# A change to a kernel

A Trainium2 kernel in raw Bass. Each change is traced through the code before it is run; then its result is given, and at the end why.

## The inputs

From the reference program:

~~~python
D_MODEL = 1024
BATCH = 1
SEQ = 1024
DEPTH = 2
DEC_BATCH = 8
DEC_SEQ = 1
PAST_LEN = 1024
PAGE_SIZE = 128
S5_WIDTH = D_MODEL // 2
S5_GROUP = 16
S5_GROUPS = S5_WIDTH // S5_GROUP
S5_STATE = 64
MLSTM_WIDTH = D_MODEL - S5_WIDTH
MLSTM_HEAD_DIM = 128
MLSTM_HEADS = MLSTM_WIDTH // MLSTM_HEAD_DIM
MLSTM_CHUNK = 64
ATT_HEAD_DIM = 128
ATT_HEADS = D_MODEL // ATT_HEAD_DIM
ATT_KV_HEADS = 2
ATT_GROUP = ATT_HEADS // ATT_KV_HEADS
ATT_WIDTH = ATT_HEADS * ATT_HEAD_DIM
IDX_HEADS = 8
IDX_DIM = 64
TOPK_MAX = 256
Q_BLOCK = 128
D_FF = 4 * D_MODEL
EPS = 1e-6
IN0_SIZES = (S5_WIDTH, MLSTM_WIDTH, MLSTM_WIDTH, MLSTM_WIDTH, MLSTM_WIDTH, MLSTM_HEADS, MLSTM_HEADS)
IN1_SIZES = (ATT_WIDTH, ATT_KV_HEADS * ATT_HEAD_DIM, ATT_KV_HEADS * ATT_HEAD_DIM, IDX_HEADS * IDX_DIM, IDX_DIM, IDX_HEADS)
IN0_WIDTH = sum(IN0_SIZES)
IN1_WIDTH = sum(IN1_SIZES)
kernel_name = "hybrid_s5_mlstm_dsa_decoder_step"
~~~

The reference program's inputs, by name, type and shape:

~~~text
x_prompt: float32 [1, 1024, 1024]
x_sample: float32 [8, 1, 1024]
state_s5_re: float32 [8, 32, 64]
state_s5_im: float32 [8, 32, 64]
state_mlstm_c: float32 [8, 4, 128, 128]
state_mlstm_n: float32 [8, 4, 128]
state_mlstm_m: float32 [8, 4]
cache_k: float32 [80, 128, 2, 128]
cache_v: float32 [80, 128, 2, 128]
cache_kidx: float32 [80, 128, 64]
page_table: int32 [8, 8]
norm_mix: float32 [2, 1024]
norm_mlp: float32 [2, 1024]
norm_final: float32 [1024]
w_in0: float32 [1024, 2568]
s5_lam_re: float32 [32, 64]
s5_lam_im: float32 [32, 64]
s5_log_dt: float32 [32]
s5_b_re: float32 [32, 64, 16]
s5_b_im: float32 [32, 64, 16]
s5_c_re: float32 [32, 16, 64]
s5_c_im: float32 [32, 16, 64]
s5_d: float32 [512]
w_glu: float32 [512, 512]
b_glu: float32 [512]
b_igate: float32 [4]
b_fgate: float32 [4]
w_out0: float32 [1024, 1024]
w_in1: float32 [1024, 2120]
w_out1: float32 [1024, 1024]
w_up: float32 [2, 1024, 4096]
w_down: float32 [2, 4096, 1024]
~~~

## The kernel

This version passes the check below. Parts that the changes do not touch are left out, as marked.

~~~python
import math
from contextlib import ExitStack
import concourse.bass as bass
import concourse.mybir as mybir
F32 = mybir.dt.float32
F32R = mybir.dt.float32r
I32 = mybir.dt.int32
ALU = mybir.AluOpType
ACT = mybir.ActivationFunctionType
AX_X = mybir.AxisListType.X
P = 128
D = 1024
KT = D // P
T = 1024
B = 8
N = T + B
CHUNKS = 3
CH = N // CHUNKS
TB = T // P
# ... lines 20 to 32 left out
DH = 128
MC = 128
NMC = T // MC
AH = 8
KVH = 2
AG = AH // KVH
# ... lines 39 to 48 left out
        self.sem = ctx.enter_context(nc.semaphore(name))
        self.base = 0
    def at(self, n):
        return n + self.base
    def passed(self, n):
        self.base += n
class Tiles:
    pass
class Machine:
    def __init__(self, ctx, nc, ins, outs):
        self.nc, self.ctx = nc, ctx
        self.ins, self.outs = ins, outs
        def sb(name, shape, dt=F32):
            return ctx.enter_context(nc.sbuf_tensor(name, shape, dt))
# ... lines 63 to 66 left out
        self.mark = sb("mark", [P, 4])
        self.ident = sb("ident", [P, P])
# ... lines 69 to 75 left out
        self.ps_pair = [ctx.enter_context(nc.psum_tensor(f"ps{b}", [P, 1024], F32)) for b in range(4)]
        self.ps = [self.ps_pair[b // 2][:, (b % 2) * 512:(b % 2) * 512 + 512] for b in range(8)]
# ... lines 78 to 99 left out
        self.pe_a = signal("pe_a")
        self.pe_b = signal("pe_b")
        self.pe_c = signal("pe_c")
        self.pe_d = signal("pe_d")
        self.act_a = signal("act_a")
        self.act_b = signal("act_b")
        self.act_c = signal("act_c")
        self.act_d = signal("act_d")
        self.dve_a = signal("dve_a")
        self.dve_b = signal("dve_b")
        self.dve_c = signal("dve_c")
# ... lines 111 to 137 left out
    def tile(self, stack, name, shape, side="left"):
        return stack.enter_context(self.nc.sbuf_tensor(f"{name}{self.layer}", shape, F32, side=side))
def place_wide(m, name="proj"):
    m.proj = m.tile(m.right, name, [P, 20, N], side="right")
# ... lines 142 to 169 left out
def place_mixer(m):
    m.left.close()
    m.normed = m.tile(m.mixed, "normed", [P, KT, N])
# ... lines 173 to 205 left out
        def _(sp):
            src = m.ins["x_prompt"].rearrange("b (t p) f -> p (b t) f", p=P)
            sp.dma_start(x_tok[:, 0:4, :], src[:, 0:4, :]).then_inc(m.dma_a.sem, 16)
            sp.dma_start(x_tok[:, 4:8, :], src[:, 4:8, :]).then_inc(m.dma_b.sem, 16)
            sp.dma_start(x_smp, m.ins["x_sample"].rearrange("b o f -> (b o) f")).then_inc(m.dma_c.sem, 16)
        @block.gpsimd
        def _(pool):
            nc.gpsimd.memset(m.ident[:], 0.0)
            nc.gpsimd.memset(m.ones[:], 1.0)
            nc.gpsimd.memset(m.eps[:], EPS)
            pool.drain()
            nc.gpsimd.affine_select(out=m.ident[:], in_=m.ident[:], compare_op=ALU.not_equal, fill=1.0,
                                    base=0, pattern=[[-1, P]], channel_multiplier=1).then_inc(m.consts_set.sem, 1)
# ... lines 219 to 249 left out
        def _(dve):
            nc.vector.memset(m.inv_rms[:, 0:1], 0.0).then_inc(m.set_free.sem, 2)
            nc.vector.memset(m.inv_rms[:, 1:2], 0.0).then_inc(m.unit_done.sem, 2)
            nc.vector.memset(m.inv_rms[:, 2:3], 0.0).then_inc(m.w_split.sem, 2)
            for k in range(KT):
                dve.wait_ge(m.pe_a.sem, m.pe_a.at(k + 1))
                nc.vector.tensor_copy(m.resid[:, k, 0:512], m.ps[3 * (k % 2)][:]).then_inc(m.evac_b.sem, 1)
            dve.wait_ge(m.pe_b.sem, m.pe_b.at(1))
            nc.vector.tensor_copy(m.vecs[:], m.ps[6][:, 0:48])
# ... lines 259 to 268 left out
def load_unit(sp, m, slot, j, src, raw=None):
# ... lines 270 to 272 left out
def flat(ap):
    return ap.rearrange("p a n -> p (a n)")
def parts(ap):
    return ap.bitcast(F32R)
def split_unit(pool, m, slot, j, raw=None):
# ... lines 278 to 292 left out
def unit_matmuls(pe, m, slot, j, x_hi, x_lo, ready=None):
# ... lines 294 to 299 left out
        last = product_parts(m.nc, banks, m.w_hi[:, slot, k, :], m.w_lo[:, slot, k, :], x_hi[:, k], x_lo[:, k],
                             k == 0, k == KT - 1)
# ... lines 302 to 327 left out
        ins = nc.vector.tensor_scalar(m.inv_rms[:, token_cols(c)], m.ps[6 + c % 2][:, 0:CH], 1.0 / D, EPS, ALU.mult, ALU.add)
# ... lines 329 to 360 left out
        self.flat = tile.rearrange("p a n -> p (a n)")
        self.at = 0
    def take(self, *shape, parts=P):
        n = math.prod(shape)
        ap = self.flat[0:parts, self.at:self.at + n]
        self.at += n
        assert self.at <= self.flat.shape[1], self.at
        names = "abcd"[:len(shape)]
        spec = " ".join(names)
        return ap if len(shape) == 1 else ap.rearrange(f"p ({spec}) -> p {spec}", **dict(zip(names[1:], shape[1:])))
# ... lines 371 to 379 left out
    at = a.at
# ... lines 381 to 418 left out
    at = {}
# ... lines 420 to 427 left out
    for b, slot in enumerate(((11, 6), (12, 1), (12, 6), (13, 3), (15, 5), (16, 0), (16, 4), (17, 1))):
        put(*slot, "swap_in", b)
    for b, slot in enumerate(((12, 3), (13, 0), (13, 5), (14, 0), (16, 2), (16, 7), (17, 4), (17, 7))):
        put(*slot, "swap_out", b)
    for i, slot in enumerate(((14, 4), (14, 6), (15, 0), (15, 1), (15, 2), (17, 2), (17, 5), (17, 6), (18, 1), (18, 4),
                              (18, 6))):
# ... lines 434 to 438 left out
    for slot in sorted(at):
        order += at[slot]
    return at, order, {task: n for n, task in enumerate(order)}
def phase_in0(m):
# ... lines 443 to 470 left out
    with nc.Block() as block:
# ... lines 472 to 497 left out
        def _(sp):
            def load(u):
                load_unit(sp, m, u % 2, u // 2, w_in[:, :, u * P:u * P + P])
# ... lines 501 to 1031 left out
    for slot, q in enumerate(m.side_free):
        q.passed(len([n for n in range(len(side_order) - 1) if n % 2 == slot]))
# ... lines 1034 to 1037 left out
def phase_s5_glu(m):
# ... lines 1039 to 1046 left out
    with nc.Block() as block:
        @block.sync
        def _(sp):
            for k in range(4):
                load = (m.dma_c, m.dma_d, m.dma_e, m.dma_f)[k]
                sp.dma_start(y[:, k], m.y_dram[k * P:(k + 1) * P]).then_inc(load.sem, 16)
                sp.dma_start(u[:, k], m.s5_dram[k * P:(k + 1) * P]).then_inc(load.sem, 16)
            sp.dma_start(w_glu, m.ins["w_glu"].rearrange("(k p) n -> p k n", p=P)).then_inc(m.dma_b.sem, 16)
        @block.vector
        def _(dve):
            V = nc.vector
            for k in range(4):
                load = (m.dma_c, m.dma_d, m.dma_e, m.dma_f)[k]
# ... lines 1060 to 1079 left out
        def _(act):
            for k in range(4):
                act.wait_ge(m.dve_a.sem, m.dve_a.at(k + 1))
                nc.scalar.activation(inner[:, k], inner[:, k], ACT.Tanh, scale=math.sqrt(2 / math.pi)).then_inc(m.act_a.sem, 1)
            for o in range(4):
                act.wait_ge(m.pe_a.sem, m.pe_a.at(o + 1))
                for c in range(CHUNKS):
                    last = nc.scalar.activation(gated[:, o, token_cols(c)], m.ps[3 * (o % 2) + c][:, 0:CH], ACT.Sigmoid,
                                                bias=m.b_glu[:, o:o + 1])
                last.then_inc(m.act_b.sem, 1)
# ... lines 1090 to 1103 left out
    for load in (m.dma_c, m.dma_d, m.dma_e, m.dma_f):
# ... lines 1105 to 1110 left out
    s.ig, s.lf, s.b, s.mx, s.a, s.tmp, s.mask = (a.take(N, parts=MH) for _ in range(7))
    s.sel = a.take(MH, P, parts=MH)
    s.bias = a.take(2, parts=MH)
# ... lines 1114 to 1162 left out
        def _(pool):
            nc.gpsimd.memset(s.sel, 0.0)
            nc.gpsimd.memset(s.pack, 0.0).then_inc(m.pool_b.sem, 1)
            nc.gpsimd.memset(s.mask[:, 0:T], 1.0)
            pool.drain()
            nc.gpsimd.memset(s.mask[:, 0:T:MC], 0.0)
            nc.gpsimd.affine_select(out=s.sel, in_=s.sel, compare_op=ALU.not_equal, fill=1.0, base=0,
                                    pattern=[[-1, MH], [0, P]], channel_multiplier=1).then_inc(m.pool_a.sem, 1)
# ... lines 1171 to 1230 left out
        def _(pe):
            pe.wait_ge(m.act_c.sem, m.act_c.at(1))
            for c in range(NMC):
                nc.tensor.transpose(m.ps[c // 4][:, (c % 4) * P:(c % 4) * P + P], s.pack[:, c * MC:(c + 1) * MC], m.ident[:])
            for h in range(MH):
                nc.tensor.matmul(m.ps[2][:, NMC * h:NMC * h + NMC], s.sel[:, h], s.decay_row, start=True, stop=True)
                last = nc.tensor.matmul(m.ps[3][:, 3 * B * h:3 * B * h + 3 * B], s.sel[:, h],
                                        s.rows_s.rearrange("p q b -> p (q b)"), start=True, stop=True)
            last.then_inc(m.pe_a.sem, 1)
# ... lines 1240 to 1243 left out
def phase_ml_chunks(m):
# ... lines 1245 to 1247 left out
    ps_a, ps_s, ps_k, ps_v = m.ps[0], m.ps[1], m.ps[2], m.ps[3]
    W = DH + 1
    heads = lambda bank: bank[:].rearrange("p (h t) -> p h t", h=MH)
    with nc.Block() as block:
        @block.sync
        def _(sp):
            def stage(c, slot, first):
                if not first:
                    sp.wait_ge(m.dve_e.sem, m.dve_e.at(c - 1))
                load = m.dma_b if slot else m.dma_a
# ... lines 1258 to 1269 left out
        def _(pe):
            def scores(c, slot, first):
                load = m.dma_b if slot else m.dma_a
# ... lines 1273 to 1286 left out
            def combine(c, slot, first):
# ... lines 1288 to 1298 left out
                last.then_inc(m.pe_b.sem, 1)
            def turn(c):
                pe.wait_ge(m.dve_c.sem, m.dve_c.at(c + 1))
                for h in range(MH):
                    last = nc.tensor.transpose(m.ps[4 + h][:, W:W + DH], s.h_tok[:, h], m.ident[:])
                last.then_inc(m.pe_c.sem, 1)
# ... lines 1305 to 1318 left out
            nc.tensor.transpose(ps_a[0:MH, 0:P], s.c_state[:, :, DH], m.ident[:]).then_inc(m.pe_d.sem, 1)
        @block.scalar
        def _(act):
            def chunk(c, first):
# ... lines 1323 to 1330 left out
                if not first:
                    act.wait_ge(m.pe_b.sem, m.pe_b.at(c))
# ... lines 1333 to 1337 left out
                last.then_inc(m.act_b.sem, 1)
                act.wait_ge(m.pe_b.sem, m.pe_b.at(c + 1))
# ... lines 1340 to 1343 left out
                last.then_inc(m.act_c.sem, 1)
# ... lines 1345 to 1347 left out
            act.wait_ge(m.pe_d.sem, m.pe_d.at(1))
            nc.scalar.copy(s.n_rows[0:MH, 0], ps_a[0:MH, 0:P]).then_inc(m.act_d.sem, 1)
        @block.gpsimd
        def _(pool):
            nc.gpsimd.memset(s.c_state, 0.0)
            nc.gpsimd.memset(s.v_ext, 1.0).then_inc(m.pool_b.sem, 1)
            for c in range(NMC):
                pool.wait_ge(m.act_a.sem, m.act_a.at(c + 1))
                nc.gpsimd.affine_select(out=s.decays, in_=s.decays, compare_op=ALU.is_ge, fill=0.0, base=0,
                                        pattern=[[0, MH], [1, MC]], channel_multiplier=-1).then_inc(m.pool_a.sem, 1)
        @block.vector
        def _(dve):
            V = nc.vector
            def chunk(c, slot, first):
                dve.wait_ge(m.pe_a.sem, m.pe_a.at(c + 1))
                dve.wait_ge(m.pool_a.sem, m.pool_a.at(c + 1))
                if not first:
                    dve.wait_ge(m.pe_b.sem, m.pe_b.at(c))
                V.scalar_tensor_tensor(s.probs, heads(ps_s), scale, s.decays, ALU.mult, ALU.mult).then_inc(m.dve_a.sem, 1)
                dve.wait_ge(m.act_c.sem, m.act_c.at(c + 1))
# ... lines 1368 to 1385 left out
                if not first:
                    dve.wait_ge(m.pe_c.sem, m.pe_c.at(c))
                V.tensor_tensor(s.h_tok, s.num[:, :, 0:DH], s.den[:, 0].unsqueeze(2).to_broadcast([P, MH, DH]),
                                ALU.mult).then_inc(m.dve_c.sem, 1)
                dve.wait_ge(m.pe_c.sem, m.pe_c.at(c + 1))
# ... lines 1391 to 1407 left out
def phase_ml_samples(m):
# ... lines 1409 to 1414 left out
    v_tok = c.take(MH, DH, parts=B)
    v_one = [c.take(MH, DH, parts=B) for _ in range(2)]
    q, k, v, o = (s.tail[:, 4 * i:4 * i + 4] for i in range(4))
    flat = lambda x: x.rearrange("p h v -> p (h v)")
    with nc.Block() as block:
        @block.sync
        def _(sp):
            sp.dma_start(s.n_rows[0:B * MH, 0], m.ins["state_mlstm_n"].rearrange("b h k -> (b h) k")).then_inc(m.dma_c.sem, 16)
            def load(b, slot, first):
                if not first:
                    sp.wait_ge(m.act_a.sem, m.act_a.at(b - 1))
                sem = m.dma_b if slot else m.dma_a
                sp.dma_start(c_old[slot], m.ins["state_mlstm_c"][bass.ds(b, 1)].rearrange("b h k v -> k (b h) v")
                             ).then_inc(sem.sem, 16)
# ... lines 1429 to 1433 left out
            sp.wait_ge(m.act_b.sem, m.act_b.at(1))
# ... lines 1435 to 1437 left out
        def _(pe):
# ... lines 1439 to 1442 left out
            nc.tensor.transpose(m.ps[1][:, 0:B * MH], s.n_rows[0:B * MH, 0], m.ident[0:B * MH, 0:B * MH]).then_inc(m.pe_a.sem, 1)
            pe.wait_ge(m.dve_b.sem, m.dve_b.at(1))
            nc.tensor.transpose(m.ps[2][0:B * MH, 0:P], s.nt.rearrange("p b h -> p (b h)"), m.ident[:])
            nc.tensor.matmul(m.ps[3][:, 0:MH * B], m.ones[:], s.prod.rearrange("p h b -> p (h b)"),
                             start=True, stop=True).then_inc(m.pe_b.sem, 1)
            def spread(b, slot, first):
                pe.wait_ge(m.dve_a.sem, m.dve_a.at(b + 1))
                if not first:
                    pe.wait_ge(m.dve_c.sem, m.dve_c.at(b - 1))
                nc.tensor.matmul(m.ps[4 + slot][:], m.ones[0:B, :], flat(v_one[slot]), start=True, stop=True
                                 ).then_inc(m.pe_c.sem, 1)
            def apply(b, slot):
                pe.wait_ge(m.dve_c.sem, m.dve_c.at(b + 1))
# ... lines 1456 to 1458 left out
                last.then_inc(m.pe_d.sem, 1)
# ... lines 1460 to 1469 left out
        def _(act):
            def decayed(b, slot):
# ... lines 1472 to 1477 left out
                act.wait_ge(m.dve_c.sem, m.dve_c.at(b + 1))
                out = m.dma_h if slot else m.dma_g
                act.dma_start(m.outs["s_c"][bass.ds(b, 1)].rearrange("b h k v -> k (b h) v"), c_new[slot]).then_inc(out.sem, 16)
# ... lines 1481 to 1485 left out
            act.wait_ge(m.pe_b.sem, m.pe_b.at(1))
            nc.scalar.copy(s.n_rows[0:B * MH, 1], m.ps[2][0:B * MH, 0:P]).then_inc(m.act_b.sem, 1)
        @block.vector
        def _(dve):
# ... lines 1490 to 1500 left out
            dve.wait_ge(m.pe_b.sem, m.pe_b.at(1))
# ... lines 1502 to 1509 left out
            def alone(b, slot):
                V.tensor_scalar(v_one[slot], v_tok, m.ident[0:B, bass.ds(b, 1)], None, ALU.mult).then_inc(m.dve_a.sem, 1)
            def update(b, slot, last_pair):
                dve.wait_ge(m.pe_c.sem, m.pe_c.at(b + 1))
# ... lines 1514 to 1517 left out
                last.then_inc(m.dve_c.sem, 1)
                if not last_pair:
                    alone(b + 2, slot)
                    out = m.dma_h if slot else m.dma_g
                    dve.wait_ge(m.pe_d.sem, m.pe_d.at(b + 1))
# ... lines 1523 to 1531 left out
            dve.wait_ge(m.pe_d.sem, m.pe_d.at(B))
# ... lines 1533 to 1544 left out
def phase_out(m, w_name):
# ... lines 1546 to 1549 left out
    with nc.Block() as block:
        @block.scalar
        def _(act):
            for k in range(KT):
                nc.scalar.copy(parts(x_hi[:, k]), m.normed[:, k]).then_inc(m.tiles_ready.sem, 1)
        @block.sync
        def _(sp):
            for slot in range(2):
                load_unit(sp, m, slot, 0, w[:, :, slot * P:slot * P + P])
            sp.wait_ge(m.w_loaded0.sem, m.w_loaded0.at(16))
            sp.dma_start(m.resid[:, 0:KT // 2], m.spill[:, 0:KT // 2]).then_inc(m.x_back.sem, 16)
            sp.dma_start(m.resid[:, KT // 2:], m.spill[:, KT // 2:]).then_inc(m.dma_a.sem, 16)
            with sp.Fori(1, KT // 2) as j:
                for slot in range(2):
                    load_unit(sp, m, slot, j, w[:, :, bass.ds((j * 2 + slot) * P, P)])
        @block.gpsimd
        def _(pool):
            with pool.Fori(0, KT // 2) as j:
                for slot in range(2):
                    split_unit(pool, m, slot, j)
        @block.tensor
        def _(pe):
            unit_matmuls(pe, m, 0, 0, x_hi, x_lo, ready=norm_ready(pe, m))
            unit_matmuls(pe, m, 1, 0, x_hi, x_lo)
            with pe.Fori(1, KT // 2) as j:
                for slot in range(2):
                    unit_matmuls(pe, m, slot, j, x_hi, x_lo)
        @block.vector
        def _(dve):
            for k in range(KT):
                dve.wait_ge(m.tiles_ready.sem, m.tiles_ready.at(k + 1))
                nc.vector.tensor_tensor(parts(x_lo[:, k]), m.normed[:, k], x_hi[:, k], ALU.subtract
                                        ).then_inc(m.lo_ready.sem, 1)
            for half, back in enumerate((m.x_back, m.dma_a)):
                dve.wait_ge(back.sem, back.at(16))
                with dve.Fori(half * KT // 4, (half + 1) * KT // 4) as j:
                    for slot in range(2):
                        add_unit(dve, m, slot, j * 2 + slot, j * 2 + slot)
# ... lines 1588 to 1597 left out
        last = nc.vector.tensor_tensor(x, m.ps[3 * slot + c][:, 0:CH], x, ALU.add)
    last.then_inc(m.set_free.sem, 1)
def phase_mlp(m, layer):
# ... lines 1601 to 1605 left out
    with nc.Block() as block:
        @block.gpsimd
        def _(pool):
            with pool.Fori(0, FF_GROUPS * KT) as j:
                for slot in range(2):
                    split_unit(pool, m, slot, j)
        @block.sync
        def _(sp):
            with sp.Fori(0, FF_GROUPS) as g:
                with sp.Fori(0, KT // 2) as j:
                    for slot in range(2):
                        load_unit(sp, m, slot, g * KT + j, w_up[:, :, bass.ds(g * D + (j * 2 + slot) * P, P)])
                with sp.Fori(0, KT // 2) as j:
                    for slot in range(2):
                        load_unit(sp, m, slot, g * KT + KT // 2 + j,
                                  w_down[:, bass.ds(g, 1), :, bass.ds((j * 2 + slot) * P, P)].rearrange("p a k n -> p (a k) n"))
        @block.tensor
        def _(pe):
# ... lines 1624 to 1631 left out
            def rest(g):
                with pe.Fori(1, KT // 2) as j:
                    up(g, j)
                down(g, 0, 0, True)
                down(g, 0, 1, False)
                with pe.Fori(1, KT // 2) as j:
                    for slot in range(2):
                        down(g, j, slot, False)
# ... lines 1640 to 1645 left out
        def _(act):
            norm_act(act, m, m.g_mlp[layer])
            norm_root(act, m)
            with act.Fori(0, FF_GROUPS * KT // 2) as i:
                for slot in range(2):
# ... lines 1651 to 1655 left out
                    nc.scalar.copy(parts(x), m.relu[slot]).then_inc(m.act_a.sem, 1)
        @block.vector
        def _(dve):
            norm_dve(dve, m, m.g_mlp[layer])
            dve.wait_ge(m.inv_done.sem, m.inv_done.at(1))
            def low_part(g, j, slot):
                u = j * 2 + slot
                dve.wait_ge(m.act_a.sem, m.act_a.at(g * KT + u + 1))
                nc.vector.tensor_tensor(flat(parts(m.h_lo[:, bass.ds(u, 1), :])), m.relu[slot],
                                        flat(m.h_hi[:, bass.ds(u, 1), :]), ALU.subtract).then_inc(m.dve_b.sem, 1)
            def rectify(g, j, slot, first=False):
# ... lines 1667 to 1675 left out
                nc.vector.memset(m.mark[:], 0.0).then_inc(m.set_free.sem, 1)
# ... lines 1677 to 1696 left out
def phase_final(m):
# ... lines 1698 to 1703 left out
    st = m.proj[:, 5, 0:4]
    n_out = TB + 1
    with nc.Block() as block:
# ... lines 1707 to 1719 left out
        def _(pe):
            for t in range(n_out):
                n = P if t < TB else B
                if t >= 2:
                    pe.wait_ge(m.dve_b.sem, m.dve_b.at(t - 1))
                for k in range(KT):
                    last = nc.tensor.transpose(m.ps[2 * (t % 2) + k // 4][0:n, (k % 4) * P:(k % 4 + 1) * P],
                                               m.resid[:, k, t * P:t * P + n], m.ident[:])
                last.then_inc(m.pe_a.sem, 1)
        @block.scalar
        def _(act):
            for t in range(n_out):
# ... lines 1732 to 1741 left out
                nc.scalar.activation(st[0:n, 3:4], st[0:n, 2:3], ACT.Sqrt).then_inc(m.act_b.sem, 1)
        @block.vector
        def _(dve):
            V = nc.vector
            for t in range(n_out):
# ... lines 1747 to 1752 left out
                V.reciprocal(st[0:n, 2:3], st[0:n, 2:3]).then_inc(m.dve_a.sem, 1)
# ... lines 1754 to 1758 left out
                dve.wait_ge(m.act_b.sem, m.act_b.at(t + 1))
# ... lines 1760 to 1769 left out
QT, KT1, VT1, QIT, KI, KI2 = 0, 8, 10, 12, 16, 17
# ... lines 1771 to 1775 left out
    s.v_tok = c.take(TB, KVH * DH)
    s.score = [c.take(score_width(i)) for i in range(TB)]
# ... lines 1778 to 1797 left out
    s.before = x.take(B, PAGES, parts=SB)
# ... lines 1799 to 1826 left out
        def _(pool):
            for slot in range(2):
                split_unit(pool, m, slot, 0, m.raw_first)
            pool.wait_ge(m.dma_a.sem, m.dma_a.at(16))
            split(pool, m, m.last_raw, m.last_hi[:], m.last_lo[:]).then_inc(m.pool_a.sem, 1)
            with pool.Fori(1, units // 2) as j:
                for slot in range(2):
                    split_unit(pool, m, slot, j)
# ... lines 1835 to 1861 left out
        def _(act):
            norm_act(act, m, m.g_mix[1])
            norm_root(act, m)
# ... lines 1865 to 1886 left out
def phase_rows(m):
# ... lines 1888 to 1896 left out
    with nc.Block() as block:
        @block.tensor
        def _(pe):
            for t in range(n_blocks):
# ... lines 1901 to 1907 left out
                nc.tensor.transpose(m.ps[4 + t % 2][0:n, 0:IDIM + IH], x[0:IDIM + IH, KI, cols],
                                    m.ident[0:IDIM + IH, 0:IDIM + IH]).then_inc(m.pe_a.sem, 1)
        @block.vector
        def _(dve):
# ... lines 1912 to 1920 left out
            V.tensor_copy(smp[:, 2 * KVH * DH:], m.ps[4][0:B, 0:IDIM]).then_inc(m.dve_b.sem, 1)
# ... lines 1922 to 1931 left out
        def _(act):
            for t in range(TB):
                act.wait_ge(m.pe_a.sem, m.pe_a.at(t + 1))
                nc.scalar.copy(s.v_tok[:, t], m.ps[2 * (t % 2) + 1][:, 0:KVH * DH]).then_inc(m.act_a.sem, 1)
            act.wait_ge(m.pe_a.sem, m.pe_a.at(n_blocks))
            nc.scalar.copy(smp[:, KVH * DH:2 * KVH * DH], m.ps[1][0:B, 0:KVH * DH]).then_inc(m.act_b.sem, 1)
# ... lines 1938 to 1958 left out
        def _(sp):
            sp.dma_start(s.table, m.ins["page_table"].rearrange("(a b) j -> a (b j)", a=1)).then_inc(m.dma_a.sem, 16)
            sp.wait_ge(m.dve_a.sem, m.dve_a.at(TB))
            sp.dma_start(m.outs["p_k"].rearrange("b (t p) h d -> p (b t) (h d)", p=P), k_rows).then_inc(m.stored.sem, 16)
            sp.dma_start(m.outs["p_kidx"].rearrange("b (t p) d -> p (b t) d", p=P), ki_rows).then_inc(m.stored.sem, 16)
            sp.wait_ge(m.act_a.sem, m.act_a.at(TB))
            sp.dma_start(m.outs["p_v"].rearrange("b (t p) h d -> p (b t) (h d)", p=P), s.v_tok).then_inc(m.stored.sem, 16)
            sp.wait_ge(m.dve_b.sem, m.dve_b.at(1))
            sp.wait_ge(m.act_b.sem, m.act_b.at(1))
# ... lines 1968 to 1970 left out
            sp.dma_start(m.outs["s_kidx"].rearrange("b a d -> (b a) d"), smp[:, 2 * KVH * DH:]).then_inc(m.stored.sem, 16)
# ... lines 1972 to 1980 left out
def phase_index(m):
# ... lines 1982 to 1992 left out
    first, gap = 3, 5
    with nc.Block() as block:
        @block.sync
        def _(sp):
            for b in range(B):
                for j in range(PAGES):
                    page = sp.value_load(s.table[0:1, b * PAGES + j:b * PAGES + j + 1], min_val=0, max_val=last_page)
                    sp.dma_start(pages[b][:, j], m.ins["cache_kidx"][bass.ds(page, 1)].rearrange("a p d -> p (a d)")
                                 ).then_inc(m.page_in[b].sem, 16)
        @block.tensor
        def _(pe):
# ... lines 2004 to 2014 left out
            def weights_and_new():
                pe.wait_ge(m.dve_b.sem, m.dve_b.at(1))
                nc.tensor.matmul(turned[:, 0:SB], m.ones[0:IH, :], s.w_row.rearrange("p b h -> p (b h)"), start=True, stop=True)
                nc.tensor.matmul(turned[:, SB:2 * SB], m.ones[0:IDIM, :], s.qk_new.rearrange("p b h -> p (b h)"),
                                 start=True, stop=True).then_inc(m.pe_b.sem, 1)
            def turn_keys(b):
                pe.wait_ge(m.page_in[b].sem, m.page_in[b].at(16 * PAGES))
                if b == 0:
                    pe.wait_ge(m.dve_c.sem, m.dve_c.at(1))
# ... lines 2024 to 2028 left out
                last.then_inc(m.pe_c.sem, 1)
            def key_logits(b):
# ... lines 2031 to 2035 left out
                last.then_inc(m.pe_d.sem, 1)
# ... lines 2037 to 2045 left out
            nc.tensor.transpose(turned[0:SB, 0:PAGE], s.tok_score.rearrange("p b j -> p (b j)"), m.ident[:]
                                ).then_inc(m.pe_b.sem, 1)
        @block.scalar
        def _(act):
            for n, (i, h) in enumerate(steps):
                act.wait_ge(m.pe_a.sem, m.pe_a.at(n + 1))
                if n >= 2:
                    act.wait_ge(m.dve_a.sem, m.dve_a.at(n - 1))
                w = score_width(i)
                for c in range(0, w, 512):
                    e = min(w, c + 512)
                    last = nc.scalar.activation(rect[n % 2][:, c:e], m.ps[2 * (n % 3) + c // 512][:, 0:e - c], ACT.Relu)
                last.then_inc(m.act_a.sem, 1)
        @block.vector
        def _(dve):
# ... lines 2061 to 2066 left out
            def weights_and_new():
                dve.wait_ge(m.pe_b.sem, m.pe_b.at(1))
                V.tensor_copy(s.w_all.rearrange("p b h -> p (b h)"), turned[:, 0:SB])
                V.tensor_copy(s.new_idx.rearrange("p b h -> p (b h)"), turned[:, SB:2 * SB]).then_inc(m.dve_c.sem, 1)
# ... lines 2071 to 2083 left out
            def keep_keys(b):
                dve.wait_ge(m.pe_c.sem, m.pe_c.at(b + 1))
# ... lines 2086 to 2100 left out
            dve.wait_ge(m.pe_d.sem, m.pe_d.at(B))
# ... lines 2102 to 2108 left out
            dve.wait_ge(m.pe_b.sem, m.pe_b.at(2))
            V.tensor_copy(s.page_score[:, 0:PAGE], turned[0:SB, 0:PAGE])
        @block.gpsimd
        def _(pool):
            for i in range(2, TB):
                pool.wait_ge(m.dve_a.sem, m.dve_a.at(IH * (i - 1)))
                diag = s.score[i][:, i * P:(i + 1) * P]
                nc.gpsimd.affine_select(out=diag, in_=diag, compare_op=ALU.is_ge, fill=NEG, base=0,
                                        pattern=[[-1, P]], channel_multiplier=1)
# ... lines 2118 to 2127 left out
def phase_topk(m):
# ... lines 2129 to 2132 left out
    by_act = (3, 4, 5)
# ... lines 2134 to 2144 left out
    with nc.Block() as block:
        @block.sync
        def _(sp):
            for b in range(B):
                for j in range(PAGES):
                    page = sp.value_load(s.table[0:1, b * PAGES + j:b * PAGES + j + 1], min_val=0, max_val=n_pages - 1)
                    if j == 0 and b >= 2:
                        sp.wait_ge(m.pe_b.sem, m.pe_b.at(KVH * (b - 1)))
                    sp.dma_start(k_pages[b % 2][:, j], m.ins["cache_k"][bass.ds(page, 1)].rearrange("a p h d -> p (a h d)")
                                 ).then_inc(m.page_in[b].sem, 16)
        @block.tensor
        def _(pe):
            def turn_keys(t):
# ... lines 2158 to 2160 left out
                if t >= 2:
                    pe.wait_ge(m.dve_c.sem, m.dve_c.at(t - 1))
                    pe.wait_ge(m.act_b.sem, m.act_b.at(t - 1))
# ... lines 2164 to 2166 left out
                last.then_inc(m.pe_b.sem, 1)
            def key_logits(t):
                b, g = tasks[t]
                pe.wait_ge(m.dve_c.sem, m.dve_c.at(t + 1))
                pe.wait_ge(m.act_b.sem, m.act_b.at(t + 1))
                for j in range(PAGES):
                    at = (j * B + b) * AH + g * AG
                    last = nc.tensor.matmul(s_bank[:, at:at + AG], keys_t[t % 2][:, j], s.q_s[:, b, g * AG:(g + 1) * AG],
                                            start=True, stop=True)
                last.then_inc(m.pe_c.sem, 1)
# ... lines 2177 to 2192 left out
            nc.tensor.transpose(news[:, SB:2 * SB], s.page_score[:, 0:PAGE], m.ident[0:SB, 0:SB])
            nc.tensor.matmul(news[:, 2 * SB:2 * SB + B], m.ones[0:SB, :], s.last_val, start=True, stop=True
                             ).then_inc(m.pe_d.sem, 1)
        @block.scalar
        def _(act):
            def four(i, first):
                for quarter in range(4):
                    act.wait_ge(m.dve_a.sem, m.dve_a.at(i * 4 + quarter + 1))
                    for mark, (n, x, rows) in zip(marks, sets):
                        if n in by_act:
                            last = nc.scalar.activation(mark, x, ACT.Sign, bias=s.cand[:, n:n + 1], scale=-1.0,
                                                        accum_out=s.cnt[:, n:n + 1])
                    last.then_inc(m.act_a.sem, 1)
                    if quarter % 2:
                        slot = quarter // 2
                        act.wait_ge(m.pe_b.sem, m.pe_b.at(i * 2 + slot + 1))
                        if not first:
                            act.wait_ge(m.pe_c.sem, m.pe_c.at(i * 2 + slot - 1))
                        nc.scalar.copy(keys_t[slot][:, 4:8].rearrange("p j k -> p (j k)"), m.ps[2 * slot + 1][:]
                                       ).then_inc(m.act_b.sem, 1)
            four(0, True)
            with act.Fori(1, 8) as i:
                four(i, False)
        @block.vector
        def _(dve):
# ... lines 2218 to 2222 left out
            for g in range(KVH):
                ins = V.tensor_tensor(s.new_logit[:, :, g * AG:(g + 1) * AG], s.q_s[:, :, g * AG:(g + 1) * AG],
                                      m.proj[:, KT1 + g, T:N].unsqueeze(2).to_broadcast([P, B, AG]), ALU.mult)
# ... lines 2226 to 2228 left out
            for i, x, n in sets:
                w = x.shape[1] if i else PAGES * x.shape[1]
                V.memset(s.limit[:, i:i + 1], w - 2 * TOPK + 0.5 if i in by_act else w - TOPK + 0.5)
            V.drain()
            def search(step):
# ... lines 2234 to 2241 left out
                for mark, (i, x, n) in zip(marks, sets):
                    if i not in by_act:
                        V.tensor_scalar(mark[0:n], x, s.cand[0:n, i:i + 1], 0.0, ALU.is_lt, ALU.add,
# ... lines 2245 to 2250 left out
                V.tensor_tensor(s.need[:, 1:TB], s.cnt[:, 1:TB], s.limit[:, 1:TB], ALU.subtract)
# ... lines 2252 to 2262 left out
            def four(i, first):
                for quarter in range(4):
                    search(i * 4 + quarter)
                    if quarter % 2:
                        slot = quarter // 2
                        dve.wait_ge(m.pe_b.sem, m.pe_b.at(i * 2 + slot + 1))
                        if not first:
                            dve.wait_ge(m.pe_c.sem, m.pe_c.at(i * 2 + slot - 1))
                        V.tensor_copy(keys_t[slot][:, 0:4].rearrange("p j k -> p (j k)"), m.ps[2 * slot][:]
                                      ).then_inc(m.dve_c.sem, 1)
            four(0, True)
            with dve.Fori(1, 8) as i:
# ... lines 2275 to 2283 left out
            for mark, (i, x, n) in zip(marks, sets):
                if i in by_act:
                    w = x.shape[1]
                    tau = s.tau[:, i:i + 1]
                    V.tensor_scalar(mark, x, tau, 0.0, ALU.is_gt, ALU.add, accum_out=s.cnt[:, i:i + 1])
                    V.tensor_scalar(junk[:, 0:w], x, tau, -3e38, ALU.is_le, ALU.mult)
# ... lines 2290 to 2320 left out
                V.scalar_tensor_tensor(rank[0:n, 0:w], rank[0:n, 0:w], need, equal[0:n, 0:w], ALU.is_le, ALU.mult)
                V.drain()
                V.tensor_tensor(rank[0:n, 0:w], rank[0:n, 0:w], junk[0:n, 0:w], ALU.add)
                V.drain()
                V.tensor_scalar(x, rank[0:n, 0:w], -NEG, NEG, ALU.mult, ALU.add)
                V.drain()
                if i == 0:
                    V.tensor_scalar(s.last_val, s.last_row, x[:, PAGE:PAGE + 1], None, ALU.mult).then_inc(m.dve_e.sem, 1)
            dve.wait_ge(m.pe_d.sem, m.pe_d.at(1))
            V.tensor_copy(s.mask_t.rearrange("p b j -> p (b j)"), news[:, SB:2 * SB])
            V.tensor_copy(s.mask_new, news[:, 2 * SB:2 * SB + B])
            V.tensor_copy(s.new_logit.rearrange("p b h -> p (b h)"), news[:, 0:SB])
            dve.wait_ge(m.pe_c.sem, m.pe_c.at(2 * B))
            V.drain()
            V.tensor_tensor(s.s_logit, s_bank[:].rearrange("p (j b h) -> p j b h", j=PAGES, b=B),
                            s.mask_t.rearrange("p b j -> p j b").unsqueeze(3).to_broadcast([P, PAGES, B, AH]), ALU.add)
            V.tensor_tensor(s.new_logit, s.new_logit, s.mask_new.unsqueeze(2).to_broadcast([P, B, AH]), ALU.add)
    for q in (m.dve_a, m.act_a):
        q.passed(32)
    for q in (m.dve_b, m.pe_a):
        q.passed(33)
    for q in (m.pe_b, m.pe_c, m.dve_c, m.act_b):
        q.passed(2 * B)
    for q in (m.dve_d, m.dve_e, m.pe_d):
        q.passed(1)
    for q in m.page_in:
        q.passed(16 * PAGES)
def phase_attend(m):
    nc = m.nc
# ... lines 2350 to 2512 stand in the diff
    scale = DH ** -0.5
    r = Carver(m.resid[:])
    c = Carver(m.hidden[:])
    v_pages = [t.take(PAGES, KVH * DH) for _ in range(4) for t in (r, c)]
    BH = B * AH
    n_pages = m.ins["cache_v"].shape[0]
    small, o_bank = m.ps[0], m.ps[2]
    flat3 = lambda t: t.rearrange("p b h -> p (b h)")
    flat4 = s.s_logit.rearrange("p j b h -> p (j b h)")
    by_j = s.s_logit.rearrange("p j b h -> p j (b h)")
    def load_values(queue, b):
        for j in range(PAGES):
            page = queue.value_load(s.table[0:1, b * PAGES + j:b * PAGES + j + 1], min_val=0, max_val=n_pages - 1)
            queue.dma_start(v_pages[b][:, j], m.ins["cache_v"][bass.ds(page, 1)].rearrange("a p h d -> p (a h d)")
                            ).then_inc(m.page_in[b].sem, 16)
    with nc.Block() as block:
        @block.sync
        def _(sp):
            for b in range(0, B, 2):
                load_values(sp, b)
        @block.vector
        def _(dve):
            V = nc.vector
            V.tensor_reduce(flat3(s.top), s.s_logit.rearrange("p j b h -> p (b h) j"), AX_X, ALU.max).then_inc(m.dve_a.sem, 1)
            dve.wait_ge(m.pe_a.sem, m.pe_a.at(1))
            V.reduce_max(s.top_t[:, 0:1], small[0:BH, 0:P], AX_X)
            V.drain()
            V.tensor_scalar(s.top_d, m.ident[0:BH, 0:BH], s.top_t[:, 0:1], None, ALU.mult).then_inc(m.dve_a.sem, 1)
            dve.wait_ge(m.pe_a.sem, m.pe_a.at(2))
# ... lines 2542 to 2552 left out
            V.tensor_tensor(by_j, by_j, flat3(s.total).unsqueeze(1).to_broadcast([P, PAGES, BH]), ALU.mult).then_inc(m.dve_c.sem, 1)
            V.tensor_tensor(s.new_p, s.new_p, s.total, ALU.mult)
            V.drain()
            for g in range(KVH):
                heads = slice(g * AG, (g + 1) * AG)
                V.tensor_tensor(s.new_p[:, :, heads], s.new_p[:, :, heads],
                                m.proj[:, VT1 + g, T:N].unsqueeze(2).to_broadcast([P, B, AG]), ALU.mult)
            V.drain()
            dve.wait_ge(m.pe_b.sem, m.pe_b.at(B))
            V.tensor_tensor(m.normed[:, :, T:N], o_bank[:, 0:BH].rearrange("p (b h) -> p h b", b=B),
                            s.new_p.rearrange("p b h -> p h b"), ALU.add)
        @block.scalar
        def _(act):
            load_values(act, 1)
            act.wait_ge(m.dve_b.sem, m.dve_b.at(1))
            nc.scalar.activation(flat4, flat4, ACT.Exp, scale=scale)
            nc.scalar.activation(flat3(s.new_p), flat3(s.new_p), ACT.Exp, scale=scale).then_inc(m.act_a.sem, 1)
            for b in range(3, B, 2):
                load_values(act, b)
        @block.tensor
        def _(pe):
            pe.wait_ge(m.dve_a.sem, m.dve_a.at(1))
            nc.tensor.transpose(small[0:BH, 0:P], flat3(s.top), m.ident[:]).then_inc(m.pe_a.sem, 1)
# ... lines 2576 to 2579 left out
            pe.wait_ge(m.dve_c.sem, m.dve_c.at(1))
            for b in range(B):
                pe.wait_ge(m.page_in[b].sem, m.page_in[b].at(16 * PAGES))
                for g in range(KVH):
                    at = b * AH + g * AG
                    for j in range(PAGES):
                        last = nc.tensor.matmul(o_bank[:, at:at + AG], v_pages[b][:, j, g * DH:(g + 1) * DH],
                                                s.s_logit[:, j, b, g * AG:(g + 1) * AG], start=(j == 0), stop=(j == PAGES - 1))
                last.then_inc(m.pe_b.sem, 1)
    m.pe_b.passed(B)
    for q in (m.dve_a, m.pe_a):
        q.passed(3)
    for q in (m.dve_b, m.dve_c, m.act_a):
# ... lines 2593 to 2627 left out
    arrays, ins, outs = {}, {}, {}
# ... lines 2629 to 2631 left out
        ins[name] = nc.dram_tensor(f"in_{name}", a.shape, _mybir.dt.from_np(a.dtype), kind="ExternalInput").ap()
# ... lines 2633 to 2637 left out
~~~

## The check

Each version is built for the chip and then run in the instruction-level simulator with its race detector on. The run must end, and the outputs must be finite and agree with the reference within bounds. A version can fail by a data race, a semaphore race, a deadlock, NaN or inf, wrong values, a read of memory that it has not written, or a refusal by the build. The simulator fills memory that was never written with NaN and refuses most reads of bytes that still belong to an earlier tile.

## Change 1, to the kernel above

~~~diff
--- before.py
+++ after.py
@@ -2350,163 +2350,141 @@
     s = m.l1
     scale = DH ** -0.5
     r = Carver(m.resid[:])
-    q = [r.take(P) for _ in range(2)]
     masked = [r.take(T) for _ in range(2)]
-    probs_t = r.take(TB, P)
+    probs_t = [r.take(TB, P) for _ in range(2)]
     o_tok = [r.take(DH) for _ in range(2)]
     ps_s = [m.ps_pair[0], m.ps_pair[1]]
-    ps_t = m.ps_pair[2]
+    by_dve, by_act = m.ps[4], m.ps[5]
     ps_o, ps_ot = m.ps[6], m.ps[7]
     st = s.stat
-    k_t = m.proj
+    x = m.proj
+    heads = [(i, h) for i in range(TB) for h in range(AH)]
+    n_heads = len(heads)
+    def dve_blocks(i):
+        return (i + 1) // 2
     with nc.Block() as block:
-        n_units = TB * AH
-        @block.sync
-        def _(sp):
-            def load(n, h, slot, i, first):
-                if not first:
-                    sp.wait_ge(m.pe_a.sem, m.pe_a.at(n - 1))
-                sem = m.dma_b if slot else m.dma_a
-                sp.dma_start(q[slot], flat(m.proj[:, bass.ds(h, 1), i * P:(i + 1) * P])).then_inc(sem.sem, 16)
-            for i in range(TB):
-                if i == 0:
-                    load(0, 0, 0, 0, True)
-                    load(1, 1, 1, 0, True)
-                with sp.Fori(1 if i == 0 else 0, AH // 2) as j:
-                    for slot in range(2):
-                        load(i * AH + j * 2 + slot, j * 2 + slot, slot, i, False)
         @block.tensor
         def _(pe):
-            def scores(n, g, slot, i, first):
-                sem = m.dma_b if slot else m.dma_a
-                pe.wait_ge(sem.sem, sem.at((n - slot) * 8 + 16))
-                if not first:
+            def scores(n):
+                i, h = heads[n]
+                if n >= 2:
                     pe.wait_ge(m.dve_a.sem, m.dve_a.at(n - 1))
                 w = score_width(i)
                 for c in range(0, w, 512):
                     e = min(w, c + 512)
-                    last = nc.tensor.matmul(ps_s[slot][:, c:e], q[slot], flat(k_t[:, bass.ds(g + KT1, 1), c:e]),
+                    last = nc.tensor.matmul(ps_s[n % 2][:, c:e], x[:, QT + h, i * P:(i + 1) * P], x[:, KT1 + h // AG, c:e],
                                             start=True, stop=True)
                 last.then_inc(m.pe_a.sem, 1)
-            def turn_probs(n, slot, i, first):
+            def turn_probs(n):
+                i, h = heads[n]
                 pe.wait_ge(m.act_a.sem, m.act_a.at(n + 1))
-                if not first:
+                if n >= 1:
                     pe.wait_ge(m.act_b.sem, m.act_b.at(n))
                     pe.wait_ge(m.dve_b.sem, m.dve_b.at(n))
+                half = dve_blocks(i)
                 for b in range(i + 1):
-                    last = nc.tensor.transpose(ps_t[:, b * P:(b + 1) * P], masked[slot][:, b * P:(b + 1) * P], m.ident[:])
+                    to, at = (by_dve, b) if b < half else (by_act, b - half)
+                    last = nc.tensor.transpose(to[:, at * P:(at + 1) * P], masked[n % 2][:, b * P:(b + 1) * P], m.ident[:])
                 last.then_inc(m.pe_b.sem, 1)
-            def values(n, g, i, first):
+            def values(n):
+                i, h = heads[n]
+                g = h // AG
                 pe.wait_ge(m.act_b.sem, m.act_b.at(n + 1))
                 pe.wait_ge(m.dve_b.sem, m.dve_b.at(n + 1))
-                if not first:
+                if n >= 1:
                     pe.wait_ge(m.dve_c.sem, m.dve_c.at(n))
                 for b in range(i + 1):
-                    last = nc.tensor.matmul(ps_o[:, 0:DH], probs_t[:, b], s.v_tok[:, b, bass.ds(g * DH, DH)],
+                    last = nc.tensor.matmul(ps_o[:, 0:DH], probs_t[n % 2][:, b], s.v_tok[:, b, g * DH:(g + 1) * DH],
                                             start=(b == 0), stop=(b == i))
                 last.then_inc(m.pe_c.sem, 1)
-            def turn(n, slot, first):
+            def turn(n):
                 pe.wait_ge(m.dve_c.sem, m.dve_c.at(n + 1))
-                if not first:
+                if n >= 1:
                     pe.wait_ge(m.act_c.sem, m.act_c.at(n))
-                nc.tensor.transpose(ps_ot[:, 0:P], o_tok[slot], m.ident[:]).then_inc(m.pe_d.sem, 1)
-            for i in range(TB):
-                n0 = i * AH
-                scores(n0, 0, 0, i, i == 0)
-                scores(n0 + 1, 0, 1, i, i == 0)
-                turn_probs(n0, 0, i, i == 0)
-                scores(n0 + 2, 0, 0, i, False)
-                values(n0, 0, i, i == 0)
-                turn(n0, 0, i == 0)
-                turn_probs(n0 + 1, 1, i, False)
-                scores(n0 + 3, 0, 1, i, False)
-                values(n0 + 1, 0, i, False)
-                turn(n0 + 1, 1, False)
-                with pe.Fori(1, AH // 2 - 1) as j:
-                    for slot in range(2):
-                        n = n0 + j * 2 + slot
-                        turn_probs(n, slot, i, False)
-                        scores(n + 2, (j + 1) // 2, slot, i, False)
-                        values(n, j // 2, i, False)
-                        turn(n, slot, False)
-                for slot in range(2):
-                    n = n0 + AH - 2 + slot
-                    turn_probs(n, slot, i, False)
-                    values(n, KVH - 1, i, False)
-                    turn(n, slot, False)
+                nc.tensor.transpose(ps_ot[:, 0:P], o_tok[n % 2], m.ident[:]).then_inc(m.pe_d.sem, 1)
+            scores(0)
+            scores(1)
+            for n in range(n_heads + 2):
+                if n < n_heads:
+                    turn_probs(n)
+                if n + 2 < n_heads:
+                    scores(n + 2)
+                if 0 <= n - 1 < n_heads:
+                    values(n - 1)
+                if n >= 2:
+                    turn(n - 2)
         @block.vector
         def _(dve):
             V = nc.vector
-            def mask(n, slot, i, first):
+            def mask(n):
+                i, h = heads[n]
                 w = score_width(i)
-                a = 4 * slot
+                a = 4 * (n % 4)
                 dve.wait_ge(m.pe_a.sem, m.pe_a.at(n + 1))
-                V.memset(m.mark[:, 0:1], 0.0)
-                if not first:
+                if n >= 2:
                     dve.wait_ge(m.pe_b.sem, m.pe_b.at(n - 1))
-                V.memset(m.mark[:, 1:2], 0.0)
-                V.tensor_tensor_reduce(masked[slot][:, 0:w], ps_s[slot][:, 0:w], s.score[i], 1.0, -3e38, ALU.add, ALU.max,
+                V.tensor_tensor_reduce(masked[n % 2][:, 0:w], ps_s[n % 2][:, 0:w], s.score[i], 1.0, -3e38, ALU.add, ALU.max,
                                        st[:, a:a + 1])
                 V.drain()
                 V.tensor_scalar(st[:, a + 1:a + 2], st[:, a:a + 1], -scale, None, ALU.mult).then_inc(m.dve_a.sem, 1)
-            def copy_t(n, slot, i):
-                half = (i + 1) // 2
+            def copy_t(n):
+                i, h = heads[n]
+                half = dve_blocks(i)
                 dve.wait_ge(m.pe_b.sem, m.pe_b.at(n + 1))
-                V.memset(m.mark[:, 2:3], 0.0)
-                ins = V.tensor_copy(probs_t[:, 0:half].rearrange("p a n -> p (a n)"), ps_t[:, 0:half * P]) if half else \
+                if n >= 2:
+                    dve.wait_ge(m.pe_c.sem, m.pe_c.at(n - 1))
+                ins = V.tensor_copy(probs_t[n % 2][:, 0:half].rearrange("p a n -> p (a n)"), by_dve[:, 0:half * P]) if half else \
                     V.memset(m.mark[:, 3:4], 0.0)
                 ins.then_inc(m.dve_b.sem, 1)
-            def norm(n, slot):
-                a = 4 * slot
+            def norm(n):
+                a = 4 * (n % 4)
+                dve.wait_ge(m.pe_c.sem, m.pe_c.at(n + 1))
+                if n >= 2:
+                    dve.wait_ge(m.pe_d.sem, m.pe_d.at(n - 1))
                 V.reciprocal(st[:, a + 3:a + 4], st[:, a + 2:a + 3])
                 V.drain()
-                dve.wait_ge(m.pe_c.sem, m.pe_c.at(n + 1))
-                V.tensor_scalar(o_tok[slot], ps_o[:, 0:DH], st[:, a + 3:a + 4], None, ALU.mult).then_inc(m.dve_c.sem, 1)
-            for i in range(TB):
-                n0 = i * AH
-                mask(n0, 0, i, i == 0)
-                mask(n0 + 1, 1, i, i == 0)
-                with dve.Fori(0, AH // 2 - 1) as j:
-                    for slot in range(2):
-                        n = n0 + j * 2 + slot
-                        copy_t(n, slot, i)
-                        norm(n, slot)
-                        mask(n + 2, slot, i, False)
-                for slot in range(2):
-                    n = n0 + AH - 2 + slot
-                    copy_t(n, slot, i)
-                    norm(n, slot)
+                V.tensor_scalar(o_tok[n % 2], ps_o[:, 0:DH], st[:, a + 3:a + 4], None, ALU.mult).then_inc(m.dve_c.sem, 1)
+            mask(0)
+            mask(1)
+            for n in range(n_heads + 1):
+                if n < n_heads:
+                    copy_t(n)
+                if n + 2 < n_heads:
+                    mask(n + 2)
+                if n >= 1:
+                    norm(n - 1)
         @block.scalar
         def _(act):
-            def exps(n, slot, i):
-                a = 4 * slot
+            def exps(n):
+                i, h = heads[n]
+                a = 4 * (n % 4)
                 w = score_width(i)
                 act.wait_ge(m.dve_a.sem, m.dve_a.at(n + 1))
-                nc.scalar.activation(masked[slot][:, 0:w], masked[slot][:, 0:w], ACT.Exp, bias=st[:, a + 1:a + 2],
+                nc.scalar.activation(masked[n % 2][:, 0:w], masked[n % 2][:, 0:w], ACT.Exp, bias=st[:, a + 1:a + 2],
                                      scale=scale, accum_out=st[:, a + 2:a + 3]).then_inc(m.act_a.sem, 1)
-            def rest(n, h, slot, i):
-                half = (i + 1) // 2
+            def copy_t(n):
+                i, h = heads[n]
+                half = dve_blocks(i)
                 act.wait_ge(m.pe_b.sem, m.pe_b.at(n + 1))
-                act.wait_ge(m.dve_b.sem, m.dve_b.at(n + 1))
-                nc.scalar.copy(probs_t[:, half:i + 1].rearrange("p a n -> p (a n)"), ps_t[:, half * P:(i + 1) * P]
+                if n >= 2:
+                    act.wait_ge(m.pe_c.sem, m.pe_c.at(n - 1))
+                nc.scalar.copy(probs_t[n % 2][:, half:i + 1].rearrange("p a n -> p (a n)"), by_act[:, 0:(i + 1 - half) * P]
                                ).then_inc(m.act_b.sem, 1)
+            def out(n):
+                i, h = heads[n]
                 act.wait_ge(m.pe_d.sem, m.pe_d.at(n + 1))
-                nc.scalar.copy(flat(m.normed[:, bass.ds(h, 1), i * P:(i + 1) * P]), ps_ot[:, 0:P]).then_inc(m.act_c.sem, 1)
-            for i in range(TB):
-                n0 = i * AH
-                exps(n0, 0, i)
-                exps(n0 + 1, 1, i)
-                with act.Fori(0, AH // 2 - 1) as j:
-                    for slot in range(2):
-                        h = j * 2 + slot
-                        rest(n0 + h, h, slot, i)
-                        exps(n0 + h + 2, slot, i)
-                for slot in range(2):
-                    rest(n0 + AH - 2 + slot, AH - 2 + slot, slot, i)
-    m.dma_a.passed(16 * n_units // 2)
-    m.dma_b.passed(16 * n_units // 2)
-    for x in (m.pe_a, m.pe_b, m.pe_c, m.pe_d, m.act_a, m.act_b, m.act_c, m.dve_a, m.dve_b, m.dve_c):
-        x.passed(n_units)
+                nc.scalar.copy(m.normed[:, h, i * P:(i + 1) * P], ps_ot[:, 0:P]).then_inc(m.act_c.sem, 1)
+            exps(0)
+            exps(1)
+            for n in range(n_heads + 2):
+                if n < n_heads:
+                    copy_t(n)
+                if n + 2 < n_heads:
+                    exps(n + 2)
+                if n >= 2:
+                    out(n - 2)
+    for q in (m.pe_a, m.pe_b, m.pe_c, m.pe_d, m.act_a, m.act_b, m.act_c, m.dve_a, m.dve_b, m.dve_c):
+        q.passed(n_heads)
 def phase_attend_samples(m):
     nc = m.nc
     s = m.l1
~~~

### Trace

1. Inventory, in diff order.
 - Buffers: `q` tiles go, `probs_t` becomes two slots. `ps_t` becomes `by_dve` (bank 4) and `by_act` (bank 5). `x = m.proj` and a static list `heads` are added.
 - sync block: removed with its DMAs on `dma_a`/`dma_b`.
 - tensor: `scores` reads `x` directly. `turn_probs` writes two banks. `values` lags by one head and `turn` by two.
 - vector: `mask` loses two `mark` memsets and uses `4 * (n % 4)`. `copy_t` loses a memset and gains a `pe_c` wait. `norm` gains a `pe_d` wait and runs one head late.
 - scalar: `rest` splits into `copy_t` and `out`, and the `dve_b` wait goes. `out` lags by two.
 - Tail: the `dma_a`/`dma_b` `passed` calls go; ten signals pass `n_heads`.

2. Space in `m.resid`. Its shape is used as KT by N, 8 * 1032 = 8256 floats. New takes: 2048 for `masked`, 2 * 1024 for `probs_t`, 256 for `o_tok`, total 4352; the old total was 3584. Does the growth overrun something live? `phase_attend_samples` next carves four 2048-float pages from the start of `m.resid`, so nothing it needs lies in the first 8192 floats. Data needed only here are `s.score`, `s.v_tok` and `s.stat`. The first two are taken from a Carver `c`; its parent, and the line that makes `stat`, are left out. The printed lines show no overlap.

3. Operands of `scores`. `x[:, QT + h, i * P:(i + 1) * P]` is [128,128], and `x[:, KT1 + h // AG, c:e]` is at most 512 wide. For n=63: i=7, h=7, query tile 7, key tile 9. The removed DMA copied exactly `m.proj[:, h, i*P:(i+1)*P]`, with QT = 0, so the values match. `m.proj` is written in earlier phases and not in this block; output goes to `m.normed`. `x` is not rebound, since the tail loop now uses `q`. Both operands are SBUF F32 and legal for TensorE.

4. PSUM extents. Bank 4 holds `half` blocks of 128, bank 5 the rest. i=0: 0 and 1. i=3: 2 and 2. i=6: 3 and 4. i=7: 4 and 4. Four blocks are 512 floats, exactly one bank. The score pairs use banks 0-3, `ps_o` 6 and `ps_ot` 7. No overlap.

5. Counts. `scores` runs for 0, 1 and then 2..63. `values(n - 1)` runs for 0..63 with n up to 64; `turn(n - 2)` for 0..63 with n up to 65. DVE `norm(n - 1)` covers 0..63 over n = 1..64. ACT `out` covers 0..63. Each signal gets 64 increments, matching `passed(n_heads)`. With the DMAs gone, `dma_a` and `dma_b` correctly keep their bases.

6. Can the new orders deadlock? Trip 0: PE `turn_probs(0)` waits `act_a` 1, from `exps(0)`, which needs `mask(0)` and `scores(0)`, all in prologues. PE `scores(2)` waits `dve_a` 1. DVE trip 0 is `copy_t(0)`, `mask(2)` waiting `pe_a` 3 and `pe_b` 1, both from PE trip 0. ACT trip 0 copies, then `exps(2)` waits `dve_a` 3.
 Trip 10: `turn_probs(10)` needs `act_a` 11 (ACT trip 8) and copies 9 (trip 9). `values(9)` needs `dve_c` 9, norm(8), in DVE trip 9. `turn(8)` needs `dve_c` 9 and `act_c` 8, out(7), in ACT trip 9. DVE trip 10: `copy_t(10)` needs `pe_b` 11 and `pe_c` 9, values(8), PE trip 9; `mask(12)` needs `pe_a` 13; `norm(9)` needs `pe_c` 10 and `pe_d` 8, turn(7), PE trip 9. ACT trip 10: `out(8)` needs `pe_d` 9 from PE trip 10.
 Last: PE trip 65 `turn(63)` needs norm(63) in DVE trip 64 and out(62) in ACT trip 64. Every wait points to an earlier trip, or to an earlier place in a same-trip order without a cycle.

7. `masked` and score banks. `mask(12)` overwrites slot 0 after `pe_b.at(11)`, the end of `turn_probs(10)`, which itself waited for `exps(10)`. `scores(12)` overwrites pair 0 after `dve_a.at(11)`; that increment sits behind `mask(10)`'s `V.drain()`. Closed.

8. Banks 4 and 5, with the `dve_b` wait gone from ACT. That wait kept the two copying engines apart. Could they collide? DVE reads only bank 4, ACT only bank 5. By the Trainium skill's page "PSUM — Partial Sum Buffer", different banks may be accessed at once. PE `turn_probs(n)` waits both `act_b.at(n)` and `dve_b.at(n)` before writing either bank. DVE reading bank 4 during PE writes to 0-3, 6 or 7 is likewise clean.

9. `probs_t`. Copy 10 writes slot 0 after `pe_c.at(9)`, the end of values(8), the last reader; both engines have this wait. `values(10)` waits copies 11 on both counters. Heads 0 and 1 need no prior reader. At each i growth every block 0..i is written: DVE 0..half-1, ACT half..i. No stale block is read.

10. Banks 6 and 7 and `o_tok`. `values(10)` waits `dve_c` 10, norm(9) done. `norm(10)` writes `o_tok[0]` after `pe_d` 9, turn(8) done. `turn(10)` waits `act_c` 10, out(9) done, before bank 7. `out(10)` waits `pe_d` 11. `values` accumulates with start at b=0 and no other group enters bank 6.

11. Statistics. Head 10 uses columns 8..11, shared next with head 14. Is the sum safe until norm(10)? `exps(14)` writes column 10 after `dve_a` 15; `mask(14)` is in DVE trip 12 and `norm(10)` in trip 11, whose reciprocal is drained. `mask(14)` writes 8 and 9 after `pe_b` 13, which follows `exps(12)` and so `exps(10)`. `norm(10)` reads column 10 after `pe_c` 11, behind `turn_probs(10)` and its `act_a` wait. A two-slot index would have failed, since `exps(12)` could precede norm(10); four slots do not.
 Width: columns reach 4*3+3 = 15, so 16 are needed where 8 were used. The size of `s.stat` is in an unprinted line and is not guessed at.

12. Same-engine hazards after removing the memsets. The Trainium skill's page on VectorE perf modes warns that its pipeline flush does not protect a read-after-write. The pairs here are reduce then scale, and reciprocal then scale; both keep `V.drain()` between. `mask(n+2)` followed by `norm(n-1)` share no bytes: different stat groups, `masked` against `o_tok`. The remaining `mark` memset for i=0 repeats only after a wait reaching its own `dve_b` through `pe_b`. Consecutive waits ahead of one op also appear in `phase_ml_chunks`, and each here is a plain threshold. No dependency needed the removed writes.

13. Forecast. Every reused buffer has a wait on its last reader, and counts and order close. The riskiest new access is the rotation of `st` under the delayed `norm`; `a = 4 * (n % 4)`, with `mask(n+4)` issued behind `norm(n)`, closes it in time. The residual doubt is only the unseen width of `s.stat`. A pass is expected.

Verdict before the run: it passes the check (chance of passing: 86 in 100).

### Result

The version passed the check. It also gave the right result on a Trainium2 chip.

## Why change 1 passed

A near version failed with a data race:

~~~text
PsumBankConflict: PSUM bank conflict (core 0): DVE READ(ps2) and the earlier Activation READ(ps2) both use PSUM bank 4, partitions 0-31, and nothing orders them: the earlier instruction is Activation instruction #630 and engine DVE is only synchronized with Activation instructions through #627.
Prior Instruction I-13437 : ACT TensorCopy wait:S[pe_c]>=47 out=[dt.float32@resid_set+2176:[[8256, 128], [1, 128]]] in=[dt.float32@ps2_set+128:[[1024, 128], [1, 128]]]  update:S[act_b]++1
Current Instruction I-12658 : DVE TensorCopy wait:S[pe_c]>=47 out=[dt.float32@resid_set+2048:[[8256, 128], [1, 128]]] in=[dt.float32@ps2_set:[[1024, 128], [1, 128]]]  update:S[dve_b]++1
~~~

From that version to this one:

~~~diff
--- before.py
+++ after.py
@@ -2355,5 +2355,5 @@
     o_tok = [r.take(DH) for _ in range(2)]
     ps_s = [m.ps_pair[0], m.ps_pair[1]]
-    ps_t = m.ps_pair[2]
+    by_dve, by_act = m.ps[4], m.ps[5]
     ps_o, ps_ot = m.ps[6], m.ps[7]
     st = s.stat
@@ -2382,6 +2382,8 @@
                     pe.wait_ge(m.act_b.sem, m.act_b.at(n))
                     pe.wait_ge(m.dve_b.sem, m.dve_b.at(n))
+                half = dve_blocks(i)
                 for b in range(i + 1):
-                    last = nc.tensor.transpose(ps_t[:, b * P:(b + 1) * P], masked[n % 2][:, b * P:(b + 1) * P], m.ident[:])
+                    to, at = (by_dve, b) if b < half else (by_act, b - half)
+                    last = nc.tensor.transpose(to[:, at * P:(at + 1) * P], masked[n % 2][:, b * P:(b + 1) * P], m.ident[:])
                 last.then_inc(m.pe_b.sem, 1)
             def values(n):
@@ -2432,5 +2434,5 @@
                 if n >= 2:
                     dve.wait_ge(m.pe_c.sem, m.pe_c.at(n - 1))
-                ins = V.tensor_copy(probs_t[n % 2][:, 0:half].rearrange("p a n -> p (a n)"), ps_t[:, 0:half * P]) if half else \
+                ins = V.tensor_copy(probs_t[n % 2][:, 0:half].rearrange("p a n -> p (a n)"), by_dve[:, 0:half * P]) if half else \
                     V.memset(m.mark[:, 3:4], 0.0)
                 ins.then_inc(m.dve_b.sem, 1)
@@ -2467,5 +2469,5 @@
                 if n >= 2:
                     act.wait_ge(m.pe_c.sem, m.pe_c.at(n - 1))
-                nc.scalar.copy(probs_t[n % 2][:, half:i + 1].rearrange("p a n -> p (a n)"), ps_t[:, half * P:(i + 1) * P]
+                nc.scalar.copy(probs_t[n % 2][:, half:i + 1].rearrange("p a n -> p (a n)"), by_act[:, 0:(i + 1 - half) * P]
                                ).then_inc(m.act_b.sem, 1)
             def out(n):
~~~

The change drops ACT's `act.wait_ge(m.dve_b.sem, m.dve_b.at(n + 1))`, which had kept its copy behind DVE's in the passing kernel. Both copies now follow the same `pe_b` and `pe_c` counts and may read PSUM together.

`by_dve, by_act = m.ps[4], m.ps[5]` keeps this sound. The `to, at` line of `turn_probs` puts at most four 128-float blocks in each bank, so DVE reads only bank 4 and ACT only bank 5. PE refills either bank only after `act_b.at(n)` and `dve_b.at(n)`.

The near version kept both halves in `ps_t = m.ps_pair[2]`. Its message shows DVE reading `ps2_set` at 0 (I-12658) and ACT reading it at +128 (I-13437), 128 floats each and both in bank 4. Both show `pe_c` >= 47, and nothing orders them. The destinations, `resid_set+2048` and `+2176`, are slot 0 of `probs_t`, blocks 0 and 1. That fits i=1 and an even head, likely the first head of that block row. By the split, i=1 to 6 would share bank 4, and i=7 would not.

The rule is in the message, and the Trainium skill's PSUM page says the same: two engines must not access one bank and quadrant together, even as two reads of different columns. By that page the near version would be at risk on a chip too (not run).

The trace in hindsight. The forecast was right. Step 8 decided it: it asked what the removed `dve_b` wait had protected and closed the question with the split between banks 4 and 5. Step 4 supplied the extents, at most four blocks or 512 floats per bank. Step 13 ranked the `st` rotation as riskiest, while the near version broke at step 8's place.



Steps 2 and 11 rested on left-out lines: what lies beside the larger carve in `m.resid`, and the width of `s.stat`, where columns up to 15 are now used against 7 before. The pass in the simulator and the right result on the chip settle both doubts in practice.

To carry over. When a change removes the wait between two engines that copy parts of one PSUM result, compute for each loop size which banks each engine reads. Disjoint columns of one bank and quadrant are not enough when nothing orders the two engines; then the writer must place the parts in separate banks or quadrants and wait for both readers.
